# A change to a kernel

A Trainium2 kernel in raw Bass. Each change is traced through the code before it is run; then its result is given, and at the end why.

## The inputs

From the reference program:

~~~python
D_MODEL = 1024
BATCH = 1
SEQ = 256
DEPTH = 1
CONV_WIDTH = D_MODEL
CONV_K = 3
RWKV_HEAD = 64
RWKV_HEADS = D_MODEL // RWKV_HEAD
RWKV_WIDTH = RWKV_HEADS * RWKV_HEAD
DECAY_LORA = 64
AAA_LORA = 64
GATE_LORA = 160
N_EXPERTS = 32
TOP_K = 4
D_FF = D_MODEL
SWIGLU_ALPHA = 1.702
SWIGLU_LIMIT = 7.0
MOE_BLOCK = 256
NORM_EPS = 1e-5
GN_EPS = 64e-5
CONV_COLS = 3 * CONV_WIDTH
RWKV_COLS = 3 * RWKV_WIDTH + DECAY_LORA + AAA_LORA + GATE_LORA
GATE_COLS = 2 * D_MODEL
PROJ_COLS = CONV_COLS + RWKV_COLS + GATE_COLS
kernel_name = "hybrid_conv_rwkv7_moe_block"
_drawn_inputs = setup_inputs
def setup_inputs(seed: int = 0) -> dict:
    key = jax.random.key(seed)
    ks = jax.random.split(key, 24)
    L = DEPTH
    nrm = lambda k, shape, scale: jax.random.normal(k, shape, jnp.float32) * scale
    return {
        "x": nrm(ks[0], (BATCH, SEQ, D_MODEL), 1.0),
        "norm_mix_g": 1.0 + nrm(ks[1], (L, D_MODEL), 0.02),
        "w_in": nrm(ks[2], (L, D_MODEL, PROJ_COLS), D_MODEL ** -0.5),
        "conv_w": nrm(ks[3], (L, CONV_K, CONV_WIDTH), CONV_K ** -0.5),
        "shift_mu": jax.random.uniform(ks[4], (L, RWKV_COLS), jnp.float32),
        "decay_w0": jax.random.uniform(ks[5], (L, RWKV_WIDTH), jnp.float32, minval=-6.0, maxval=-1.0),
        "decay_w2": nrm(ks[6], (L, DECAY_LORA, RWKV_WIDTH), 0.1 * DECAY_LORA ** -0.5),
        "iclr_a0": nrm(ks[7], (L, RWKV_WIDTH), 0.5),
        "iclr_a2": nrm(ks[8], (L, AAA_LORA, RWKV_WIDTH), 0.1 * AAA_LORA ** -0.5),
        "gate_g2": nrm(ks[9], (L, GATE_LORA, RWKV_WIDTH), GATE_LORA ** -0.5),
        "k_k": 0.85 + nrm(ks[10], (L, RWKV_WIDTH), 0.02),
        "k_a": 1.0 + nrm(ks[11], (L, RWKV_WIDTH), 0.02),
        "r_k": nrm(ks[12], (L, RWKV_HEADS, RWKV_HEAD), 0.1),
        "ln_x_g": 1.0 + nrm(ks[13], (L, RWKV_WIDTH), 0.02),
        "ln_x_b": nrm(ks[14], (L, RWKV_WIDTH), 0.01),
        "w_out": nrm(ks[15], (L, D_MODEL, D_MODEL), D_MODEL ** -0.5),
        "norm_ffn_g": 1.0 + nrm(ks[16], (L, D_MODEL), 0.02),
        "router_w": nrm(ks[17], (L, D_MODEL, N_EXPERTS), D_MODEL ** -0.5),
        "router_b": nrm(ks[18], (L, N_EXPERTS), 0.01),
        "exp_w1": nrm(ks[19], (L, N_EXPERTS, D_MODEL, 2 * D_FF), D_MODEL ** -0.5),
        "exp_b1": nrm(ks[20], (L, N_EXPERTS, 2 * D_FF), 0.01),
        "exp_w2": nrm(ks[21], (L, N_EXPERTS, D_FF, D_MODEL), D_FF ** -0.5),
        "exp_b2": nrm(ks[22], (L, N_EXPERTS, D_MODEL), 0.01),
        "norm_final_g": 1.0 + nrm(ks[23], (D_MODEL,), 0.02),
    }
def setup_inputs(seed=0):
    import zlib
    import numpy as np
    out = dict(_drawn_inputs(seed))
    spreads = {}
    factors = {'decay_w2': 8.0,
     'k_k': 3.589,
     'k_a': 4.402,
     'ln_x_g': 3.316,
     'ln_x_b': 5.148,
     'exp_b1': 8.0,
     'exp_b2': 8.0,
     'norm_final_g': 2.9}
    for name, (base, spread) in spreads.items():
        noise = np.random.default_rng([zlib.crc32(name.encode()), seed]).standard_normal(out[name].shape)
        drawn = base * np.exp(spread * noise) if base else spread * noise
        out[name] = __import__('jax').numpy.asarray(drawn.astype(out[name].dtype))
    for name, factor in factors.items():
        out[name] = (out[name] * factor).astype(out[name].dtype)
    return out
~~~

## The kernel

This version passes the check below. Parts that the changes do not touch are left out, as marked.

~~~python
from contextlib import ExitStack
import numpy as np
import concourse.bass as bass
from concourse import mybir
ALU = mybir.AluOpType
ACT = mybir.ActivationFunctionType
F32 = mybir.dt.float32
BF16 = mybir.dt.bfloat16
I32 = mybir.dt.int32
U32 = mybir.dt.uint32
AX_X = mybir.AxisListType.X
P = 128
T = 256
D = 1024
TT = T // P
KT = D // P
HEAD = 64
E = 32
TOP = 4
CAP = 64
NORM_EPS, GN_EPS = 1e-5, 64e-5
ALPHA, LIMIT = 1.702, 7.0
KAPPA = float(np.exp(-0.5))
FAR = 1.0e4
COL_GB, COL_GC, COL_XIN = 0, D, 2 * D
COL_R, COL_K, COL_V = 3 * D, 4 * D, 5 * D
COL_LORA = 6 * D
LORA = 288
COL_GATE_CONV = COL_LORA + LORA
COL_GATE_RWKV = COL_GATE_CONV + D
CHUNK = 512
CONSTS = ["ident", "above", "above_eq", "below", "below16", "above16", "pair16", "pair32",
          "head_ones", "ones", "slot", "expert", "pick"]
C_AT = {n: i * P for i, n in enumerate(CONSTS)}
PARAMS = [("norm_mix_g", 8), ("mu_r", 8), ("mu_k", 8), ("mu_v", 8), ("mu_lora", 3), ("w0", 8), ("a0", 8),
# ... lines 36 to 40 left out
NPAR = _n
def constants():
    p, f = np.arange(P)[:, None], np.arange(P)[None, :]
    pair = lambda b: (p // (2 * b) == f // (2 * b)) & (p // b % 2 == 0) & (f // b % 2 == 1)
    same16 = p // 16 == f // 16
    m = {
        "ident": p == f, "above": f > p, "above_eq": f >= p, "below": f < p,
        "below16": (f < p) & same16, "above16": (f > p) & same16,
        "pair16": pair(16), "pair32": pair(32),
        "head_ones": p // HEAD == f // HEAD, "ones": p == p + 0 * f,
        "slot": f % CAP + 0 * p, "expert": f % E + 0 * p, "pick": (p % E == f % E) & (p < 3 * E),
    }
    return np.concatenate([np.asarray(m[n], np.float32) for n in CONSTS], axis=1)
def build(nc, x, w_in, w_out, norm_ffn_g, norm_final_g, w2, a2, g2, router_w, router_b,
          exp_w1, exp_b1, exp_w2, exp_b2, params, consts, out):
    with ExitStack() as ctx:
        def sb(name, shape, dt=F32):
            return ctx.enter_context(nc.sbuf_tensor(name, shape, dt))
        def sem(name):
            return ctx.enter_context(nc.semaphore(name))
# ... lines 61 to 65 left out
        flat = lambda i: work[:, i]
        i_XN, i_CS, i_TMP, i_GC, i_GB, i_SW, i_XI, i_BON, i_G, i_G2 = range(10)
        Y = SW
# ... lines 69 to 81 left out
        C = lambda n, w=P: cst[:, C_AT[n]:C_AT[n] + w]
        pc = lambda n, m, h=P: par[0:h, P_AT[n] + m:P_AT[n] + m + 1]
        ps = [ctx.enter_context(nc.psum_tensor(f"ps{i}", [P, 512], F32)) for i in range(8)]
# ... lines 85 to 98 left out
        late_in = sem("late_in")
        gffn_in = sem("gffn_in")
        h3_cast = sem("h3_cast")
        h3_left = sem("h3_left")
# ... lines 103 to 133 left out
        dve_h = sem("dve_h")
        act_h = sem("act_h")
        pe_h = sem("pe_h")
        rounds_in = sem("rounds_in")
        gates_copied = sem("gates_copied")
        sel_ready = sem("sel_ready")
        gathered = sem("gathered")
        gate_turned = sem("gate_turned")
        xe_ready = sem("xe_ready")
        gt_ready = sem("gt_ready")
# ... lines 144 to 149 left out
        act_turned = sem("act_turned")
        at_ready = sem("at_ready")
        y_ready = sem("y_ready")
        combined = sem("combined")
# ... lines 154 to 160 left out
        NIN = len(stream)
        stream += [(w_out, 0, CHUNK), (w_out, CHUNK, CHUNK)]
        def chunk(n):
            s = 2 * (n % 3)
            return ring[:, s:s + 2, :].rearrange("p s c -> p (s c)").rearrange("p (k c) -> p k c", k=KT)
        def chunk_in(n):
            return slot_in[2 * (n % 3)], 16 * (n // 3 + 1)
# ... lines 168 to 170 left out
        N_SHIFT = 27
        def blocks_until(n):
            last = max(i for i, blk in enumerate(blocks) if blk[0] == n)
            return last + 1 + (3 * KT if last >= N_SHIFT else 0)
        NPE, ND, NA = 18, 16, 8
        def flat_ring(i):
            return ring[:, i]
        def shifted(b):
            n, _, h = blocks[b]
            if b < 3:
                return CS[0:h, b, :]
            return (Kt, R, V)[(b - 3) // 8][:, (b - 3) % 8, :]
        SLOT = [2, 3, 11, 6, 7, 8, 9, 10, 0, 1, 4, 5]
        HB = flat(i_XN).rearrange("p (t d) -> p t d", t=TT)
        HN = flat(i_CS).rearrange("p (t d) -> p t d", t=TT)
        HNT = arr(flat(i_TMP))
# ... lines 187 to 191 left out
        b1m = flat(i_G2)[0:3 * E, 1024:2048].bitcast(BF16)
        gffn = flat(i_G)[:, 0:1024]
        gfin = flat(i_G)[:, 1024:2048]
        b2s = flat(i_BON)[:, 0:1024]
        yt = flat(i_GB)[:, 1024:2048]
        xe, glu, sig, lin = (flat(i_XI)[:, 512 * i:512 * i + 512] for i in range(4))
        actb, actT, yb, gts = (flat(i_SW)[:, 512 * i:512 * i + 512] for i in range(4))
        late = vtok[:].rearrange("p c d -> p (c d)")
        rw = late[:, 0:KT * E].rearrange("p (k e) -> p k e", k=KT)
        rb = late[:, 256:256 + E]
# ... lines 202 to 206 left out
        gw = sb("gw", [P, TT, E + 1])
        msk = sb("msk", [P, TT, E])
        rk = sb("rk", [P, TT, E + 1])
        hot = ktok[:, 512:512 + TT * TOP * E].rearrange("p (t e k) -> p t e k", t=TT, k=TOP)
        gwT = late[0:E, 512:512 + T]
        cnt = sb("cnt", [P, 8])
        rounds = sb("rounds", [P, 1], I32)
        sel = sb("sel", [P, TT, CAP], BF16)
        gsel = ktok[:, 0:T].rearrange("p (t n) -> p t n", t=TT)
        oh = sb("oh", [3 * E, CAP], BF16)
        block = ctx.enter_context(nc.Block())
        @block.sync
        def _(sp):
            for t in range(TT):
                sp.dma_start(flat(i_G2)[:, t * D:(t + 1) * D], x[0, t * P:(t + 1) * P, :]).then_inc(x_in[t], 16)
            sp.dma_start(cst[:], consts).then_inc(const_in, 16)
            sp.dma_start(par[:], params).then_inc(const_in, 16)
            for n, (w, c0, width) in enumerate(stream):
                if n >= 3:
                    sp.wait_ge(blk_done, blocks_until(n - 3))
                s, _ = chunk_in(n)
                sp.dma_start(chunk(n)[:, :, 0:width],
                             w[0].rearrange("(k p) n -> p k n", p=P)[:, :, c0:c0 + width]).then_inc(s, 16)
                if n == 2:
                    sp.dma_start(flat(i_GB)[0:64, 0:D], w2[0]).then_inc(lora_in, 16)
                    sp.dma_start(flat(i_GB)[64:128, 0:D], a2[0]).then_inc(lora_in, 16)
                    sp.dma_start(flat(i_GB)[:, D:2 * D], g2[0, 0:P]).then_inc(lora_in, 16)
                    sp.dma_start(flat(i_XI)[0:32, 0:D], g2[0, P:P + 32]).then_inc(lora_in, 16)
            def load_expert(e, it):
                for j in range(12):
                    sp.wait_ge(w_used, it * 12 + j + 1)
                    if j < 8:
                        src = exp_w1[0, bass.ds(e, 1), j * P:(j + 1) * P, :].rearrange("a p n -> p (a n)")
                        dst = ring[:, SLOT[j], :]
                    else:
                        src = exp_w2[0, bass.ds(e, 1), (j - 8) * 2 * P:(j - 7) * 2 * P, :].rearrange(
                            "a (s p) n -> p (a s) n", p=P)
                        dst = ring[:, SLOT[j], :].rearrange("p (s n) -> p s n", s=2)
                    sp.dma_start(dst, src).then_inc(expert_in[j], 16)
            with sp.Fori(0, E) as e:
                load_expert(e, e)
            sp.wait_ge(rounds_in, 1)
            n_rounds = sp.value_load(rounds[0:1, 0:1], min_val=1, max_val=4)
            with sp.If(n_rounds > 1):
                with sp.Fori(1, n_rounds) as r:
                    with sp.Fori(0, E) as e:
                        load_expert(e, r * E + e)
            with sp.Else():
                sp.nop()
            for t in range(TT):
                sp.wait_ge(out_ready, t + 1)
                sp.dma_start(out[0, t * P:(t + 1) * P, :], HB[:, t, :]).then_inc(out_done, 16)
            sp.wait_ge(out_done, 16 * TT)
        @block.tensor
        def _(pe):
# ... lines 262 to 272 left out
            def bank_free(b):
                if b < 4:
                    pe.wait_ge(xn_ready, KT)
                elif b - 4 < N_SHIFT:
                    pe.wait_ge(blk_shifted, b - 3)
                else:
                    pe.wait_ge(blk_copied, b - 3 - N_SHIFT)
            def project(b, n, c0, width):
                bank_free(b)
                s, v = chunk_in(n)
                pe.wait_ge(s, v)
                for k in range(KT):
                    last = mm(ps[b % 4][0:width, 0:T], chunk(n)[:, k, c0:c0 + width], XN[:, k, :],
                              start=k == 0, stop=k == KT - 1)
                last.then_inc(blk_done, 1)
            def head_sums(src, banks):
                for i, b in enumerate(banks):
                    last = mm(ps[b][:, :], C("head_ones"), src[:, 512 * i:512 * i + 512], start=True, stop=True)
                last.then_inc(pe_sum, 1)
# ... lines 292 to 335 left out
            def four(c, bank, lhs, rhs):
                for i in range(4):
                    last = mm(ps[4 * c + bank][:, i * P:(i + 1) * P], lhs(i), rhs(i), start=True, stop=True)
                return last
            def head(arr_, bt, c):
                rows, m0 = slice(64 * (bt % 2), 64 * (bt % 2) + 64), 4 * (bt // 2)
                return lambda i: arr_[rows, m0 + i, tok(c)]
            u = lambda arr_, c: (lambda i: U4(arr_[:, c, :], i))
            def first(bt, c):
                if bt:
                    pe.wait_ge(dve_l[c], bt * ND)
                    pe.wait_ge(act_l[c], bt * NA)
                four(c, 0, head(AA, bt, c), head(KK, bt, c))
                four(c, 1, head(KK, bt, c), head(AA, bt, c)).then_inc(pe_l[c], 1)
            def second(bt, c):
                if bt:
                    pe.wait_ge(y_taken[c], bt)
                    if not c:
                        pe.wait_ge(s_taken, bt)
                four(c, 2, head(Kt, bt, c), head(KK, bt, c))
                four(c, 3, head(Kt, bt, c), head(R, bt, c)).then_inc(pe_l[c], 1)
# ... lines 357 to 404 left out
                def product_z(c):
                    if c:
                        pe.wait_ge(s_taken, bt + 1)
                    for i in range(4):
                        z = Q4(ps[4 * c + 3], i)
                        last = mm(z, U4(mAK[:, c, :], i), vtok[:, c, hcol(i)], start=True, stop=not c)
                        if c:
                            last = mm(z, KK[rows, m0 + i, tok(1)], st[rows, m0 + i, :], start=False, stop=True)
                    last.then_inc(z_done[c], 1)
# ... lines 414 to 418 left out
                                last = nc.tensor.transpose(U4(ps[4 * c], i), U4(mE[:, c, :], i), C("ident"))
# ... lines 420 to 442 left out
                def product_u(c):
                    pe.wait_ge(z_taken[c], bt + 1)
                    for i in range(4):
                        last = mm(Q4(ps[4 * c + 3], 4 + i), U4(mE[:, c, :], i), Q4(zb[:, c, :], i), start=True, stop=True)
                    last.then_inc(u_made[c], 1)
                def product_y(c):
                    pe.wait_ge(u_taken[c], bt + 1)
                    pe.wait_ge(dve_l[c], bt * ND + 16)
                    for i in range(4):
                        o = ps[4 * c + 2][rows, i * P:(i + 1) * P]
                        mm(o, Q4(ub[:, c, :], i), U4(mRB[:, c, :], i), start=True, stop=False)
                        last = mm(o, vtok[:, c, hcol(i)], U4(mRK[:, c, :], i), start=False, stop=not c)
                        if c:
                            last = mm(o, st[rows, m0 + i, :], R[rows, m0 + i, tok(1)], start=False, stop=True)
                    last.then_inc(y_made[c], 1)
# ... lines 458 to 480 left out
            def out_product(t, half, k0, n=4):
                s, v = chunk_in(NIN + half)
                pe.wait_ge(s, v)
                for k in range(k0, k0 + n):
                    last = mm(ps[2 * t + half][:, :], Y[:, k, t * P:(t + 1) * P], chunk(NIN + half)[:, k, :],
                              start=k == 0, stop=k == KT - 1)
                return last
# ... lines 488 to 503 left out
            for t in range(TT):
                pe.wait_ge(dve_h, 2 + 2 * t)
                for k in range(KT):
                    last = nc.tensor.transpose(ps[4 + 2 * t + k // 4][:, (k % 4) * P:(k % 4) * P + P],
                                               HN[:, t, k * P:(k + 1) * P], C("ident"))
                    if k % 4 == 3:
                        last.then_inc(pe_h, 1)
            pe.wait_ge(late_in, 16 * 4)
            for t in range(TT):
                pe.wait_ge(act_h, 2 + 2 * t + 2)
                for k in range(KT):
                    last = mm(ps[t][:, 0:E], HNT[:, k, t * P:(t + 1) * P], rw[:, k, :],
                              start=k == 0, stop=k == KT - 1)
                last.then_inc(pe_h, 1)
            pe.wait_ge(dve_h, 6)
            mm(ps[7][:, 0:E], C("above"), msk[:, 0, :], start=True, stop=True)
            mm(ps[7][:, E:2 * E], C("ones"), msk[:, 0, :], start=True, stop=False)
            mm(ps[7][:, E:2 * E], C("above"), msk[:, 1, :], start=False, stop=True)
            mm(ps[7][:, 2 * E:3 * E], C("ones"), msk[:, 0, :], start=True, stop=False)
            mm(ps[7][:, 2 * E:3 * E], C("ones"), msk[:, 1, :], start=False, stop=True)
            pe.wait_ge(dve_h, 7)
            for t in range(TT):
                last = nc.tensor.transpose(ps[5][0:E, t * P:(t + 1) * P], gw[:, t, 0:E], C("ident"))
            last.then_inc(pe_h, 1)
            def gather():
                for k in range(KT):
                    for t in range(TT):
                        for s in range(3):
                            last = mm(ps[6][:, k * CAP:(k + 1) * CAP], H3[:, t, s, k * P:(k + 1) * P],
                                      sel[:, t, :], start=t + s == 0, stop=t + s == 3)
                last.then_inc(gathered, 1)
            def turn_gates():
                for t in range(TT):
                    last = nc.tensor.transpose(ps[7][:, t * P:(t + 1) * P], gsel[:, t, :], C("ident"))
                last.then_inc(gate_turned, 1)
            pe.wait_ge(gates_copied, 1)
            for t in range(TT):
                for half in range(2):
                    mm(ps[2 * t + half][:, :], gwT[:, t * P:(t + 1) * P], b2s[0:E, half * 512:half * 512 + 512],
                       start=True, stop=True)
            pe.wait_ge(sel_ready, 4)
            pe.wait_ge(h3_cast, 3 * TT)
            gather()
            turn_gates()
            n_rounds = pe.value_load(rounds[0:1, 0:1], min_val=1, max_val=4)
            with pe.Fori(0, n_rounds) as r:
                with pe.Fori(0, E) as e:
                    it = r * E + e
                    pe.wait_ge(u_free, it + 1)
                    for part in range(2):
                        for half in range(2):
                            last = mm(ps[4 + part][64 * half:64 * half + 64, :], oh[:, :],
                                      b1s[0:3 * E, part * D + half * 512:part * D + half * 512 + 512],
                                      start=True, stop=False)
                    last.then_inc(b1_used, 1)
                    pe.wait_ge(xe_ready, it + 1)
                    for k in range(8):
                        pe.wait_ge(expert_in[k], (it + 1) * 16)
                        for part in range(2):
                            for half in range(2):
                                last = mm(ps[4 + part][64 * half:64 * half + 64, :], xe[:, k * CAP:(k + 1) * CAP],
                                          ring[:, SLOT[k], part * D + half * 512:part * D + half * 512 + 512],
                                          start=False, stop=k == 7)
                        last.then_inc(w_used, 1)
                    pe.wait_ge(act_ready, it + 1)
                    for c in range(4):
                        last = nc.tensor.transpose(ps[6][:, c * P:(c + 1) * P], actb[:, c * P:(c + 1) * P], C("ident"))
                    last.then_inc(act_turned, 1)
                    pe.wait_ge(gt_ready, it + 1)
                    pe.wait_ge(at_ready, it + 1)
                    for j in range(4):
                        pe.wait_ge(expert_in[8 + j], (it + 1) * 16)
                        for i in range(2):
                            k = 2 * j + i
                            lhs = actT[:, (k % 4) * P + (k // 4) * CAP:(k % 4) * P + (k // 4) * CAP + CAP]
                            for half in range(2):
                                last = mm(ps[7][64 * half:64 * half + 64, :], lhs,
                                          ring[:, SLOT[8 + j], i * D + half * 512:i * D + half * 512 + 512],
                                          start=k == 0, stop=k == 7)
                        last.then_inc(w_used, 1)
                    pe.wait_ge(sel_ready, (it + 2) * 4)
                    gather()
                    pe.wait_ge(y_ready, it + 1)
                    for t in range(TT):
                        for half in range(2):
                            last = mm(ps[2 * t + half][:, :], gts[64 * half:64 * half + 64, t * P:(t + 1) * P],
                                      yb[64 * half:64 * half + 64, :], start=False, stop=False, skip_group_check=True)
                    last.then_inc(combined, 1)
                    turn_gates()
        @block.scalar
        def _(act):
            af = nc.scalar.activation
# ... lines 596 to 602 left out
            for k in range(KT):
                act.wait_ge(xt_done, k + 1)
                af(XN[:, k, :], ps[k % 4][:, 0:T], ACT.Copy, scale=pc("norm_mix_g", k)).then_inc(xn_ready, 1)
            act.wait_ge(dve_rms, 3)
            for b in range(N_SHIFT):
                h = blocks[b][2]
                act.wait_ge(blk_done, b + 1)
                af(shifted(b), ps[b % 4][0:h, 0:T], ACT.Copy, scale=inv[0:h, b:b + 1]).then_inc(blk_scaled, 1)
                if b == 2:
                    act.wait_ge(blk_shifted, 3)
# ... lines 613 to 618 left out
            for kind, dst in enumerate((SW, AA, G, GC, XI, GB, G1, G2)):
                for m in range(KT):
# ... lines 621 to 626 left out
                    elif kind < 6:
                        af(o, i, ACT.Copy).then_inc(blk_copied, 1)
                    else:
                        af(o, i, ACT.Sigmoid).then_inc(blk_copied, 1)
# ... lines 631 to 634 left out
                if kind == 4:
                    act.wait_ge(dve_step, 3)
                    af(flat(i_SW), flat(i_SW), ACT.Exp, scale=-KAPPA).then_inc(act_step, 1)
                    af(flat(i_TMP), flat(i_CS), ACT.Exp, scale=-KAPPA).then_inc(act_step, 1)
                    act.wait_ge(act_step, 3)
                    af(flat(i_CS), flat(i_CS), ACT.Exp, scale=KAPPA).then_inc(act_step, 1)
                    af(dec[:], dec[:], ACT.Exp, scale=-KAPPA).then_inc(act_step, 1)
            for n in range(8):
                dst = (vtok[:, 0], vtok[:, 1], btok[:], ktok[:])[n // 2][:, 512 * (n % 2):512 * (n % 2) + 512]
                act.wait_ge(pe_tok, n + 1)
                af(dst, ps[n][:, :], ACT.Copy).then_inc(act_tok, 1)
            def root(half):
                act.wait_ge(y_var, half + 1)
                af(yt, yt, ACT.Sqrt).then_inc(y_root, 1)
            act.wait_ge(dve_step, 6)
            for bt in range(4):
                if bt == 1:
                    act.wait_ge(factors_ready, 1)
                    for s in range(3):
                        act.dma_start(b1f[E * s:E * s + E, :], exp_b1[0]).then_inc(b1_in, 16)
                q, m0 = bt % 2, 4 * (bt // 2)
                rows = slice(64 * q, 64 * q + 64)
                n_pe = lambda c, k: bt * NPE + k
                def take(c, k, dst, bank):
                    act.wait_ge(pe_l[c], n_pe(c, k))
                    af(dst[:, c, :], ps[4 * c + bank][:, :], ACT.Copy).then_inc(act_l[c], 1)
                def take_z(c):
                    act.wait_ge(z_done[c], bt + 1)
                    af(zb[:, c, :], ps[4 * c + 3][:, 0:4 * HEAD], ACT.Copy).then_inc(z_taken[c], 1)
                for k, first, second in ((4, mP, mPT), (6, mA, mAT)):
                    for c in range(2):
# ... lines 666 to 670 left out
                for lv in range(3):
                    for c in range(2):
                        if lv < 2:
                            take(c, 10 + 3 * lv, mPT, 0)
                        else:
                            act.wait_ge(pe_l[c], n_pe(c, 10 + 3 * lv))
                            quarter = lambda t: t[0:64, :].rearrange("p (i n) -> p i n", i=4)[:, :, 0:64]
                            af(quarter(mPT[:, c, :]), quarter(ps[4 * c]), ACT.Copy).then_inc(act_l[c], 1)
                    if bt == 2 and lv == 0:
                        root(0)
                    if lv == 2:
                        take_z(0)
                for c in range(2):
                    if c:
                        take_z(1)
                    act.wait_ge(u_made[c], bt + 1)
                    af(ub[:, c, :], ps[4 * c + 3][:, 4 * HEAD:8 * HEAD], ACT.Copy).then_inc(u_taken[c], 1)
                    act.wait_ge(y_made[c], bt + 1)
                    af(Y[rows, m0:m0 + 4, c * P:(c + 1) * P],
                       ps[4 * c + 2][rows, :].rearrange("p (m t) -> p m t", m=4), ACT.Copy).then_inc(y_taken[c], 1)
            act.wait_ge(w_used, 8)
            for t in range(TT):
                act.dma_start(HB[:, t, :], x[0, t * P:(t + 1) * P, :]).then_inc(xres_in, 16)
            act.dma_start(rw, router_w[0].rearrange("(k p) e -> p k e", p=P)).then_inc(late_in, 16)
            act.dma_start(rb, router_b[0:1, :].partition_broadcast(P)).then_inc(late_in, 16)
            root(1)
            act.wait_ge(merged, 3)
            act.dma_start(gffn, norm_ffn_g[0:1, :].partition_broadcast(P)).then_inc(gffn_in, 16)
            act.dma_start(gfin, norm_final_g.partition_broadcast(P)).then_inc(late_in, 16)
            act.dma_start(b2s[0:E, :], exp_b2[0]).then_inc(late_in, 16)
            def root_of_squares(t, src, dst, ready, n, signal):
                act.wait_ge(ready, n)
                af(HN[:, t, :], HB[:, t, :], ACT.Square, accum_out=col[:, src + t:src + t + 1]).then_inc(act_chain, 1)
                squares[0] += 1
                act.wait_ge(act_chain, squares[0])
                af(col[:, dst + t:dst + t + 1], col[:, src + t:src + t + 1], ACT.Sqrt, scale=1.0 / D,
                   bias=col[:, 30:31]).then_inc(signal, 1)
# ... lines 708 to 710 left out
            def part(s_, t):
                if s_ == 0:
                    act.wait_ge(dve_h, 2 + 2 * t)
                else:
                    act.wait_ge(h3_left, 2 * (s_ - 1) + t + 1)
                af(H3[:, t, s_, :], HN[:, t, :] if s_ == 0 else h3tmp[t], ACT.Copy).then_inc(h3_cast, 1)
            for t in range(TT):
                for half in range(2):
                    act.wait_ge(pe_h, 2 * t + half + 1)
                    af(HNT[:, 4 * half:4 * half + 4, t * P:(t + 1) * P],
                       ps[4 + 2 * t + half][:, :].rearrange("p (k n) -> p k n", k=4), ACT.Copy).then_inc(act_h, 1)
                part(0, t)
            for t in range(TT):
                part(1, t)
            act.wait_ge(dve_h, 5)
            af(ge[:, :, 0:TOP], ge[:, :, 0:TOP], ACT.Exp).then_inc(act_h, 1)
            for t in range(TT):
                part(2, t)
            act.wait_ge(gathered, 1)
            af(xe, ps[6][:, :], ACT.Copy).then_inc(xe_ready, 1)
            act.wait_ge(rounds_in, 1)
            n_rounds = act.value_load(rounds[0:1, 0:1], min_val=1, max_val=4)
            with act.Fori(0, n_rounds) as r:
                with act.Fori(0, E) as e:
                    it = r * E + e
                    act.wait_ge(glu_ready, it + 1)
                    af(sig, glu, ACT.Sigmoid, scale=ALPHA).then_inc(sig_ready, 1)
                    act.wait_ge(act_turned, it + 1)
                    af(actT, ps[6][:, :], ACT.Copy).then_inc(at_ready, 1)
                    act.wait_ge(gathered, it + 2)
                    af(xe, ps[6][:, :], ACT.Copy).then_inc(xe_ready, 1)
            for t in range(TT):
                root_of_squares(t, 16, 20, dve_h, 8 + t, act_h)
        @block.gpsimd
        def _(pool):
            for s_ in range(2):
                for t in range(TT):
                    pool.wait_ge(h3_cast, 2 * s_ + t + 1)
                    nc.gpsimd.tensor_tensor(h3tmp[t], HN[:, t, :] if s_ == 0 else h3tmp[t], H3[:, t, s_, :],
                                            ALU.subtract).then_inc(h3_left, 1)
        @block.vector
        def _(v):
            tt, ts, stt, cp = nc.vector.tensor_tensor, nc.vector.tensor_scalar, nc.vector.scalar_tensor_tensor, nc.vector.tensor_copy
            linked = [0]
            def link(ins):
                linked[0] += 1
                ins.then_inc(dve_chain, 1)
                v.wait_ge(dve_chain, linked[0])
            def per_feature(name, n=T):
                return par[:, P_AT[name]:P_AT[name] + KT].unsqueeze(2).to_broadcast([P, KT, n])
            def root_mean(src, dst, signal):
                ts(col[:, dst:dst + 2], col[:, src:src + 2], 1.0 / D, NORM_EPS, ALU.mult, ALU.add).then_inc(signal, 1)
# ... lines 763 to 838 left out
            def factors(step):
                if step == 0:
                    link(tt(G, G, G2, ALU.mult))
                if step == 1:
                    link(tt(BON, BON, per_feature("ln_b"), ALU.add))
                if step == 2:
                    link(tt(BON, BON, G, ALU.mult))
                if step == 3:
                    link(tt(BON, BON, XI, ALU.add))
                if step == 4:
                    link(tt(G, G, per_feature("ln_g"), ALU.mult))
                    v.sem_inc(factors_ready, 1)
# ... lines 851 to 861 left out
                    link(tt(b1f[2 * E:nb, :], b1f[2 * E:nb, :], b1m[2 * E:nb, :], ALU.subtract))
                if step == 4:
                    link(cp(b1s[2 * E:nb, :], b1f[2 * E:nb, :]))
            ys = lambda half: flat(i_SW)[:, 1024 * half:1024 * half + 1024]
            def centre(half, banks):
                v.wait_ge(pe_sum, 3 + 2 * half)
                for i, b in enumerate(banks):
                    s_ = slice(512 * i, 512 * i + 512)
                    last = stt(ys(half)[:, s_], ps[b][:, :], -1.0 / HEAD, ys(half)[:, s_], ALU.mult, ALU.add)
                link(last)
                link(tt(yt, ys(half), ys(half), ALU.mult))
                v.sem_inc(y_centred, 1)
            def variance(half, banks):
                v.wait_ge(pe_sum, 4 + 2 * half)
                for i, b in enumerate(banks):
                    last = ts(yt[:, 512 * i:512 * i + 512], ps[b][:, :], 1.0 / HEAD, GN_EPS, ALU.mult, ALU.add)
                link(last)
                v.sem_inc(y_var, 1)
# ... lines 880 to 895 left out
            def mask_first(bt, c):
                v.wait_ge(pe_l[c], bt * NPE + 1)
                for dst, bank, name in ((mAT, 0, "above16"), (mA, 1, "below16"), (mL, 1, "below")):
                    tt(b4(dst[:, c, :]), b4(ps[4 * c + bank][:, :]), mask(name), ALU.mult).then_inc(dve_l[c], 1)
            def first_e(bt, c):
                if bt:
                    v.wait_ge(u_made[c], bt)
                v.wait_ge(dve_l[c], bt * ND + 1)
                tt(b4(mE[:, c, :]), b4(mAT[:, c, :]), mask("ident"), ALU.add).then_inc(dve_l[c], 1)
            def mask_second(bt, c):
                v.wait_ge(pe_l[c], bt * NPE + 2)
                if bt:
                    v.wait_ge(y_made[c], bt)
                tt(b4(mAK[:, c, :]), b4(ps[4 * c + 2][:, :]), mask("above"), ALU.mult).then_inc(dve_l[c], 1)
                tt(b4(mRK[:, c, :]), b4(ps[4 * c + 3][:, :]), mask("above_eq"), ALU.mult).then_inc(dve_l[c], 1)
# ... lines 911 to 917 left out
                def at(c, k):
                    v.wait_ge(pe_l[c], bt * NPE + k)
                def done(c, ins):
                    ins.then_inc(dve_l[c], 1)
                def own(c, k):
                    v.wait_ge(dve_l[c], bt * ND + k)
# ... lines 924 to 977 left out
            for t in range(TT):
                v.wait_ge(wout_done, t + 1)
                v.wait_ge(xres_in, 16 * TT)
                for half in range(2):
                    s_ = slice(512 * half, 512 * half + 512)
                    last = tt(HB[:, t, s_], HB[:, t, s_], ps[2 * t + half][:, :], ALU.add)
                last.then_inc(dve_h, 1)
                v.wait_ge(gffn_in, 16)
                v.wait_ge(act_h, t + 1)
                link(nc.vector.reciprocal(col[:, 14 + t:15 + t], col[:, 12 + t:13 + t]))
                stt(HN[:, t, :], HB[:, t, :], col[:, 14 + t:15 + t], gffn, ALU.mult, ALU.mult).then_inc(dve_h, 1)
            for t in range(TT):
                v.wait_ge(pe_h, 5 + t)
                link(tt(lg[:, t, :], ps[t][:, 0:E], rb, ALU.add))
                link(nc.vector.max(mx[:, t, :], lg[:, t, :]))
# ... lines 993 to 1007 left out
            link(nc.vector.tensor_reduce(gw[:, :, 0:E], hot, AX_X, ALU.add))
            link(cp(gw[:, :, E:E + 1], gw[:, :, 0:1]))
            v.sem_inc(dve_h, 1)
            v.wait_ge(pe_h, 7)
            cp(gwT, ps[5][0:E, 0:T]).then_inc(gates_copied, 1)
            link(ts(rk[:, :, 0:E], msk[:], -FAR, FAR, ALU.mult, ALU.add))
            link(tt(rk[:, :, 0:E], rk[:, :, 0:E], ps[7][:, 0:2 * E].rearrange("p (t e) -> p t e", t=TT), ALU.add))
            link(ts(rk[:, :, E:E + 1], rk[:, :, 0:1], -float(CAP), None, ALU.add))
# ... lines 1016 to 1020 left out
            v.sem_inc(rounds_in, 1)
            n_rounds = v.value_load(rounds[0:1, 0:1], min_val=1, max_val=4)
            v.sem_inc(u_free, 1)
            def select(e):
                tt(sel[:], C("slot", CAP).unsqueeze(1).to_broadcast([P, TT, CAP]),
                   rk[:, :, bass.ds(e, 1)].to_broadcast([P, TT, CAP]), ALU.is_equal).then_inc(sel_ready, 1)
                for t in range(TT):
                    ts(gsel[:, t, :], C("slot"), rk[:, t, bass.ds(e, 1)], gw[:, t, bass.ds(e, 1)],
                       ALU.is_equal, ALU.mult).then_inc(sel_ready, 1)
                ts(oh[:], C("ones", CAP)[0:3 * E], cst[0:3 * E, bass.ds(e + C_AT["pick"], 1)], None,
                   ALU.mult).then_inc(sel_ready, 1)
            select(0)
            with v.Fori(0, n_rounds) as r:
                with v.Fori(0, E) as e:
                    it = r * E + e
                    v.wait_ge(gate_turned, it + 1)
                    cp(gts[:, 0:T], ps[7][:, 0:T]).then_inc(gt_ready, 1)
                    v.wait_ge(w_used, it * 12 + 20)
                    ts(glu, ps[4][:, :], LIMIT, None, ALU.min).then_inc(glu_ready, 1)
                    ts(lin, ps[5][:, :], LIMIT, -LIMIT, ALU.min, ALU.max).then_inc(u_free, 1)
                    v.wait_ge(u_free, it + 2)
                    v.wait_ge(glu_ready, it + 1)
                    stt(lin, lin, 1.0, glu, ALU.add, ALU.mult).then_inc(lin_ready, 1)
                    v.wait_ge(sig_ready, it + 1)
                    v.wait_ge(lin_ready, it + 1)
                    tt(actb, lin, sig, ALU.mult).then_inc(act_ready, 1)
                    select(e + 1)
                    v.wait_ge(w_used, it * 12 + 24)
                    cp(yb, ps[7][:, :]).then_inc(y_ready, 1)
                v.wait_ge(sel_ready, (r + 1) * (4 * E) + 4)
                ts(rk[:], rk[:], -float(CAP), None, ALU.add).then_inc(round_ready, 1)
                v.wait_ge(round_ready, r + 1)
            v.wait_ge(combined, n_rounds * E)
            for t in range(TT):
                for half in range(2):
                    s_ = slice(512 * half, 512 * half + 512)
                    last = tt(HB[:, t, s_], HB[:, t, s_], ps[2 * t + half][:, :], ALU.add)
                last.then_inc(dve_h, 1)
            for t in range(TT):
                v.wait_ge(act_h, 8 + t)
                link(nc.vector.reciprocal(col[:, 22 + t:23 + t], col[:, 20 + t:21 + t]))
                stt(HB[:, t, :], HB[:, t, :], col[:, 22 + t:23 + t], gfin, ALU.mult, ALU.mult).then_inc(out_ready, 1)
_DIRECT = ["x", "w_in", "w_out", "norm_ffn_g", "norm_final_g", "decay_w2", "iclr_a2", "gate_g2", "router_w",
           "router_b", "exp_w1", "exp_b1", "exp_w2", "exp_b2"]
def kernel(**inputs):
# ... lines 1066 to 1072 left out
    one = lambda n: np.asarray(inputs[n]).reshape(-1)
# ... lines 1074 to 1077 left out
    args = [nc.dram_tensor(f"in_{n}", a.shape, mybir.dt.from_np(a.dtype), kind="ExternalInput").ap()
            for n, a in arrays.items()]
    args.append(nc.dram_tensor("out_0", (1, T, D), F32, kind="ExternalOutput").ap())
# ... lines 1081 to 1084 left out
~~~

## The check

Each version is built for the chip and then run in the instruction-level simulator with its race detector on. The run must end, and the outputs must be finite and agree with the reference within bounds. A version can fail by a data race, a semaphore race, a deadlock, NaN or inf, wrong values, a read of memory that it has not written, or a refusal by the build. The simulator fills memory that was never written with NaN and refuses most reads of bytes that still belong to an earlier tile.

## Change 1, to the kernel above

~~~diff
--- before.py
+++ after.py
@@ -135,7 +135,13 @@
         act_h = sem("act_h")
         pe_h = sem("pe_h")
         rounds_in = sem("rounds_in")
-        gates_copied = sem("gates_copied")
+        b2_in = sem("b2_in")
+        b1_split = sem("b1_split")
+        b2_split = sem("b2_split")
+        b2_used = sem("b2_used")
+        oh_ready = sem("oh_ready")
+        gsel_ready = sem("gsel_ready")
+        outs_zeroed = sem("outs_zeroed")
         sel_ready = sem("sel_ready")
         gathered = sem("gathered")
         gate_turned = sem("gate_turned")
@@ -192,10 +198,13 @@
         b1m = flat(i_G2)[0:3 * E, 1024:2048].bitcast(BF16)
         gffn = flat(i_G)[:, 0:1024]
         gfin = flat(i_G)[:, 1024:2048]
-        b2s = flat(i_BON)[:, 0:1024]
+        b2f = flat(i_XI)[0:3 * E, 0:1024]
+        b2s = flat(i_G2)[0:3 * E, 1024:1536].bitcast(BF16)
+        b2m = flat(i_G2)[0:3 * E, 1536:2048].bitcast(BF16)
         yt = flat(i_GB)[:, 1024:2048]
         xe, glu, sig, lin = (flat(i_XI)[:, 512 * i:512 * i + 512] for i in range(4))
-        actb, actT, yb, gts = (flat(i_SW)[:, 512 * i:512 * i + 512] for i in range(4))
+        actb, actT, yb = (flat(i_SW)[:, 512 * i:512 * i + 512] for i in range(3))
+        gts = flat(i_SW)[:, 1536:1536 + T]
         late = vtok[:].rearrange("p c d -> p (c d)")
         rw = late[:, 0:KT * E].rearrange("p (k e) -> p k e", k=KT)
         rb = late[:, 256:256 + E]
@@ -208,7 +217,6 @@
         msk = sb("msk", [P, TT, E])
         rk = sb("rk", [P, TT, E + 1])
         hot = ktok[:, 512:512 + TT * TOP * E].rearrange("p (t e k) -> p t e k", t=TT, k=TOP)
-        gwT = late[0:E, 512:512 + T]
         cnt = sb("cnt", [P, 8])
         rounds = sb("rounds", [P, 1], I32)
         sel = sb("sel", [P, TT, CAP], BF16)
@@ -508,7 +516,7 @@
                                                HN[:, t, k * P:(k + 1) * P], C("ident"))
                     if k % 4 == 3:
                         last.then_inc(pe_h, 1)
-            pe.wait_ge(late_in, 16 * 4)
+            pe.wait_ge(late_in, 16 * 3)
             for t in range(TT):
                 pe.wait_ge(act_h, 2 + 2 * t + 2)
                 for k in range(KT):
@@ -520,11 +528,7 @@
             mm(ps[7][:, E:2 * E], C("ones"), msk[:, 0, :], start=True, stop=False)
             mm(ps[7][:, E:2 * E], C("above"), msk[:, 1, :], start=False, stop=True)
             mm(ps[7][:, 2 * E:3 * E], C("ones"), msk[:, 0, :], start=True, stop=False)
-            mm(ps[7][:, 2 * E:3 * E], C("ones"), msk[:, 1, :], start=False, stop=True)
-            pe.wait_ge(dve_h, 7)
-            for t in range(TT):
-                last = nc.tensor.transpose(ps[5][0:E, t * P:(t + 1) * P], gw[:, t, 0:E], C("ident"))
-            last.then_inc(pe_h, 1)
+            mm(ps[7][:, 2 * E:3 * E], C("ones"), msk[:, 1, :], start=False, stop=True).then_inc(pe_h, 1)
             def gather():
                 for k in range(KT):
                     for t in range(TT):
@@ -532,24 +536,28 @@
                             last = mm(ps[6][:, k * CAP:(k + 1) * CAP], H3[:, t, s, k * P:(k + 1) * P],
                                       sel[:, t, :], start=t + s == 0, stop=t + s == 3)
                 last.then_inc(gathered, 1)
-            def turn_gates():
+            def combine(count):
+                pe.wait_ge(y_ready, count)
                 for t in range(TT):
-                    last = nc.tensor.transpose(ps[7][:, t * P:(t + 1) * P], gsel[:, t, :], C("ident"))
-                last.then_inc(gate_turned, 1)
-            pe.wait_ge(gates_copied, 1)
-            for t in range(TT):
-                for half in range(2):
-                    mm(ps[2 * t + half][:, :], gwT[:, t * P:(t + 1) * P], b2s[0:E, half * 512:half * 512 + 512],
-                       start=True, stop=True)
-            pe.wait_ge(sel_ready, 4)
+                    for half in range(2):
+                        last = mm(ps[2 * t + half][:, :], gts[64 * half:64 * half + 64, t * P:(t + 1) * P],
+                                  yb[64 * half:64 * half + 64, :], start=False, stop=False, skip_group_check=True)
+                last.then_inc(combined, 1)
+            pe.wait_ge(y_ready, 1)
+            pe.wait_ge(gt_ready, 1)
+            zeros = yb.bitcast(BF16)
+            for i in range(4):
+                last = mm(ps[i][:, :], zeros[:, 0:P], zeros[:, 0:512], start=True, stop=True)
+            last.then_inc(outs_zeroed, 1)
+            pe.wait_ge(sel_ready, 1)
             pe.wait_ge(h3_cast, 3 * TT)
             gather()
-            turn_gates()
             n_rounds = pe.value_load(rounds[0:1, 0:1], min_val=1, max_val=4)
             with pe.Fori(0, n_rounds) as r:
                 with pe.Fori(0, E) as e:
                     it = r * E + e
                     pe.wait_ge(u_free, it + 1)
+                    pe.wait_ge(oh_ready, it + 1)
                     for part in range(2):
                         for half in range(2):
                             last = mm(ps[4 + part][64 * half:64 * half + 64, :], oh[:, :],
@@ -565,11 +573,22 @@
                                           ring[:, SLOT[k], part * D + half * 512:part * D + half * 512 + 512],
                                           start=False, stop=k == 7)
                         last.then_inc(w_used, 1)
+                    combine(it + 1)
+                    pe.wait_ge(sel_ready, it + 2)
+                    gather()
                     pe.wait_ge(act_ready, it + 1)
                     for c in range(4):
-                        last = nc.tensor.transpose(ps[6][:, c * P:(c + 1) * P], actb[:, c * P:(c + 1) * P], C("ident"))
+                        last = nc.tensor.transpose(ps[4][:, c * P:(c + 1) * P], actb[:, c * P:(c + 1) * P], C("ident"))
                     last.then_inc(act_turned, 1)
-                    pe.wait_ge(gt_ready, it + 1)
+                    pe.wait_ge(gsel_ready, (it + 1) * 2)
+                    for t in range(TT):
+                        last = nc.tensor.transpose(ps[7][:, t * P:(t + 1) * P], gsel[:, t, :], C("ident"))
+                    last.then_inc(gate_turned, 1)
+                    pe.wait_ge(gt_ready, it + 2)
+                    for half in range(2):
+                        last = mm(ps[7][64 * half:64 * half + 64, :], oh[:, :], b2s[:, half * 512:half * 512 + 512],
+                                  start=True, stop=False)
+                    last.then_inc(b2_used, 1)
                     pe.wait_ge(at_ready, it + 1)
                     for j in range(4):
                         pe.wait_ge(expert_in[8 + j], (it + 1) * 16)
@@ -579,17 +598,9 @@
                             for half in range(2):
                                 last = mm(ps[7][64 * half:64 * half + 64, :], lhs,
                                           ring[:, SLOT[8 + j], i * D + half * 512:i * D + half * 512 + 512],
-                                          start=k == 0, stop=k == 7)
+                                          start=False, stop=k == 7)
                         last.then_inc(w_used, 1)
-                    pe.wait_ge(sel_ready, (it + 2) * 4)
-                    gather()
-                    pe.wait_ge(y_ready, it + 1)
-                    for t in range(TT):
-                        for half in range(2):
-                            last = mm(ps[2 * t + half][:, :], gts[64 * half:64 * half + 64, t * P:(t + 1) * P],
-                                      yb[64 * half:64 * half + 64, :], start=False, stop=False, skip_group_check=True)
-                    last.then_inc(combined, 1)
-                    turn_gates()
+            combine(n_rounds * E + 1)
         @block.scalar
         def _(act):
             af = nc.scalar.activation
@@ -652,6 +663,10 @@
                     act.wait_ge(factors_ready, 1)
                     for s in range(3):
                         act.dma_start(b1f[E * s:E * s + E, :], exp_b1[0]).then_inc(b1_in, 16)
+                if bt == 2:
+                    act.wait_ge(b1_split, 1)
+                    for s in range(3):
+                        act.dma_start(b2f[E * s:E * s + E, :], exp_b2[0]).then_inc(b2_in, 16)
                 q, m0 = bt % 2, 4 * (bt // 2)
                 rows = slice(64 * q, 64 * q + 64)
                 n_pe = lambda c, k: bt * NPE + k
@@ -697,7 +712,6 @@
             act.wait_ge(merged, 3)
             act.dma_start(gffn, norm_ffn_g[0:1, :].partition_broadcast(P)).then_inc(gffn_in, 16)
             act.dma_start(gfin, norm_final_g.partition_broadcast(P)).then_inc(late_in, 16)
-            act.dma_start(b2s[0:E, :], exp_b2[0]).then_inc(late_in, 16)
             def root_of_squares(t, src, dst, ready, n, signal):
                 act.wait_ge(ready, n)
                 af(HN[:, t, :], HB[:, t, :], ACT.Square, accum_out=col[:, src + t:src + t + 1]).then_inc(act_chain, 1)
@@ -726,6 +740,7 @@
             af(ge[:, :, 0:TOP], ge[:, :, 0:TOP], ACT.Exp).then_inc(act_h, 1)
             for t in range(TT):
                 part(2, t)
+            act.wait_ge(b2_split, 6)
             act.wait_ge(gathered, 1)
             af(xe, ps[6][:, :], ACT.Copy).then_inc(xe_ready, 1)
             act.wait_ge(rounds_in, 1)
@@ -735,14 +750,28 @@
                     it = r * E + e
                     act.wait_ge(glu_ready, it + 1)
                     af(sig, glu, ACT.Sigmoid, scale=ALPHA).then_inc(sig_ready, 1)
-                    act.wait_ge(act_turned, it + 1)
-                    af(actT, ps[6][:, :], ACT.Copy).then_inc(at_ready, 1)
                     act.wait_ge(gathered, it + 2)
                     af(xe, ps[6][:, :], ACT.Copy).then_inc(xe_ready, 1)
+                    act.wait_ge(act_turned, it + 1)
+                    af(actT, ps[4][:, :], ACT.Copy).then_inc(at_ready, 1)
             for t in range(TT):
                 root_of_squares(t, 16, 20, dve_h, 8 + t, act_h)
         @block.gpsimd
         def _(pool):
+            nb = 3 * E
+            pool.wait_ge(b2_in, 48)
+            nc.gpsimd.tensor_copy(b2s, b2f).then_inc(b2_split, 1)
+            pool.wait_ge(b2_split, 1)
+            nc.gpsimd.tensor_tensor(b2f, b2f, b2s, ALU.subtract).then_inc(b2_split, 1)
+            pool.wait_ge(b2_split, 2)
+            nc.gpsimd.tensor_copy(b2m, b2f).then_inc(b2_split, 1)
+            pool.wait_ge(b2_split, 3)
+            nc.gpsimd.tensor_tensor(b2f[2 * E:nb, :], b2f[2 * E:nb, :], b2m[2 * E:nb, :], ALU.subtract).then_inc(b2_split, 1)
+            pool.wait_ge(b2_split, 4)
+            nc.gpsimd.tensor_copy(b2s[E:2 * E, :], b2m[E:2 * E, :]).then_inc(b2_split, 1)
+            pool.wait_ge(b2_split, 5)
+            nc.gpsimd.tensor_copy(b2s[2 * E:nb, :], b2f[2 * E:nb, :]).then_inc(b2_split, 1)
+            pool.wait_ge(b2_split, 6)
             for s_ in range(2):
                 for t in range(TT):
                     pool.wait_ge(h3_cast, 2 * s_ + t + 1)
@@ -862,6 +891,7 @@
                     link(tt(b1f[2 * E:nb, :], b1f[2 * E:nb, :], b1m[2 * E:nb, :], ALU.subtract))
                 if step == 4:
                     link(cp(b1s[2 * E:nb, :], b1f[2 * E:nb, :]))
+                    v.sem_inc(b1_split, 1)
             ys = lambda half: flat(i_SW)[:, 1024 * half:1024 * half + 1024]
             def centre(half, banks):
                 v.wait_ge(pe_sum, 3 + 2 * half)
@@ -1008,8 +1038,9 @@
             link(nc.vector.tensor_reduce(gw[:, :, 0:E], hot, AX_X, ALU.add))
             link(cp(gw[:, :, E:E + 1], gw[:, :, 0:1]))
             v.sem_inc(dve_h, 1)
+            nc.vector.memset(yb, 0.0).then_inc(y_ready, 1)
+            nc.vector.memset(gts, 0.0).then_inc(gt_ready, 1)
             v.wait_ge(pe_h, 7)
-            cp(gwT, ps[5][0:E, 0:T]).then_inc(gates_copied, 1)
             link(ts(rk[:, :, 0:E], msk[:], -FAR, FAR, ALU.mult, ALU.add))
             link(tt(rk[:, :, 0:E], rk[:, :, 0:E], ps[7][:, 0:2 * E].rearrange("p (t e) -> p t e", t=TT), ALU.add))
             link(ts(rk[:, :, E:E + 1], rk[:, :, 0:1], -float(CAP), None, ALU.add))
@@ -1021,20 +1052,24 @@
             v.sem_inc(rounds_in, 1)
             n_rounds = v.value_load(rounds[0:1, 0:1], min_val=1, max_val=4)
             v.sem_inc(u_free, 1)
-            def select(e):
+            def pick_rows(e):
                 tt(sel[:], C("slot", CAP).unsqueeze(1).to_broadcast([P, TT, CAP]),
                    rk[:, :, bass.ds(e, 1)].to_broadcast([P, TT, CAP]), ALU.is_equal).then_inc(sel_ready, 1)
+            def pick_gates(e):
                 for t in range(TT):
                     ts(gsel[:, t, :], C("slot"), rk[:, t, bass.ds(e, 1)], gw[:, t, bass.ds(e, 1)],
-                       ALU.is_equal, ALU.mult).then_inc(sel_ready, 1)
+                       ALU.is_equal, ALU.mult).then_inc(gsel_ready, 1)
+            def pick_bias(e):
                 ts(oh[:], C("ones", CAP)[0:3 * E], cst[0:3 * E, bass.ds(e + C_AT["pick"], 1)], None,
-                   ALU.mult).then_inc(sel_ready, 1)
-            select(0)
+                   ALU.mult).then_inc(oh_ready, 1)
+            pick_rows(0)
+            pick_gates(0)
+            pick_bias(0)
             with v.Fori(0, n_rounds) as r:
                 with v.Fori(0, E) as e:
                     it = r * E + e
-                    v.wait_ge(gate_turned, it + 1)
-                    cp(gts[:, 0:T], ps[7][:, 0:T]).then_inc(gt_ready, 1)
+                    v.wait_ge(gathered, it + 1)
+                    pick_rows(e + 1)
                     v.wait_ge(w_used, it * 12 + 20)
                     ts(glu, ps[4][:, :], LIMIT, None, ALU.min).then_inc(glu_ready, 1)
                     ts(lin, ps[5][:, :], LIMIT, -LIMIT, ALU.min, ALU.max).then_inc(u_free, 1)
@@ -1044,13 +1079,19 @@
                     v.wait_ge(sig_ready, it + 1)
                     v.wait_ge(lin_ready, it + 1)
                     tt(actb, lin, sig, ALU.mult).then_inc(act_ready, 1)
-                    select(e + 1)
+                    v.wait_ge(gate_turned, it + 1)
+                    v.wait_ge(combined, it + 1)
+                    cp(gts, ps[7][:, 0:T]).then_inc(gt_ready, 1)
+                    pick_gates(e + 1)
+                    v.wait_ge(b2_used, it + 1)
+                    pick_bias(e + 1)
                     v.wait_ge(w_used, it * 12 + 24)
                     cp(yb, ps[7][:, :]).then_inc(y_ready, 1)
-                v.wait_ge(sel_ready, (r + 1) * (4 * E) + 4)
+                v.wait_ge(sel_ready, (r + 1) * E + 1)
+                v.wait_ge(gsel_ready, (r + 1) * (2 * E) + 2)
                 ts(rk[:], rk[:], -float(CAP), None, ALU.add).then_inc(round_ready, 1)
                 v.wait_ge(round_ready, r + 1)
-            v.wait_ge(combined, n_rounds * E)
+            v.wait_ge(combined, n_rounds * E + 1)
             for t in range(TT):
                 for half in range(2):
                     s_ = slice(512 * half, 512 * half + 512)
~~~

### Trace

1. The hunks, in order.
 - Semaphores: `gates_copied` goes; `b2_in`, `b1_split`, `b2_split`, `b2_used`, `oh_ready`, `gsel_ready`, `outs_zeroed` come.
 - Views: `b2f` on XI [96,1024] fp32; `b2s`, `b2m` on G2 columns 1024:1536 and 1536:2048 as bf16; `gts` 256 wide; `gwT` gone.
 - PE prologue: `late_in` 48; `pe_h` 7 on the last rank matmul; `combine(count)`; zero matmuls into ps0..3; `sel_ready` 1.
 - PE loop: combine and gather move ahead of `act_ready`; actb turns into ps4; gates turn in ps7; b2 bias opens ps7; a last `combine` follows.
 - ACT: b2 DMAs at bt 2, old b2 DMA gone, wait on `b2_split`, xe before actT.
 - Pool: six split instructions.
 - DVE: `b1_split`, two memsets, `select` cut in three, new order and final counts.

2. Counts in the prologue. `late_in` has rw, rb and gfin left, so 3 × 16 = 48. `pe_h` gets 4 from transposes, 2 from logits, 1 from ranks: 7, and DVE's `v.wait_ge(pe_h, 7)` now waits for exactly the ps7 matmuls it reads. `dve_h` 7 is no longer awaited by PE, but its increment stays, so the closing waits at 8 and 9 keep their meaning.

3. Is the b2 split legal and right? All operands are SBUF, so Pool may touch them. b2s takes the high part of 96 rows; b2f becomes the rest; b2m its bf16; rows 64:96 lose b2m; then b2s rows 32:64 take the middle and 64:96 the low part. `pick` is one where p%32 == e%32 for p < 96, so `oh` sums the three parts. The Trainium skill's GPSIMD page says consecutive Pool instructions are no barrier between cores; each step here waits for `b2_split` 1, 2, 3, 4, 5, 6. `b2_in` 48 is the full total of its three DMAs.

4. Who else owns those bytes? XI is read by `tt(BON, BON, XI, ALU.add)`, linked before `factors_ready`, which ACT awaits at bt 1. b2s and b2m lie on b1m; `v.sem_inc(b1_split, 1)` follows a linked step 4, hence every b1m read. b2f's DMA waits for it. Afterwards xe overwrites XI 0:512 only past `act.wait_ge(b2_split, 6)`, and glu (512:1024) only after `w_used` 20, which PE reaches past `xe_ready`. PE's first read of b2s is past the same `xe_ready` 1. The views b1f and b1s and any unseen reader in merge are left out and are not judged.

5. Can ACT's `act.wait_ge(b1_split, 1)` at bt 2 hang? It needs DVE to finish split step 4 without ACT's bt 2 copies. The b1 DMAs are issued at bt 1, so the data can be there; the call site of split_b1 is left out. This stays open, without evidence of a cycle.

6. The zero start. DVE memsets yb (SW 1024:1536) and gts (1536:1792) after both `wout_done` waits, so Y's readers are done. Any other aliases of the Y view in the lines left out are not judged. PE waits `y_ready` 1 and `gt_ready` 1; `yb.bitcast(BF16)` is [128,1024], and 0:P and 0:512 fit. ps0 and ps1 logits were read by linked instructions before, and ps2 and ps3 before that. The PSUM page says a start matmul clears the bank's bits and sets those it writes; 128 partitions × 512 columns cover each bank, so later `start=False` adds.

7. Trip it=0. PE: `u_free` 1, `oh_ready` 1, b1 bias to ps4/ps5, `xe_ready` 1, eight weight steps bring `w_used` to 20 (the earlier 12 included). `combine(1)` needs `y_ready` 1, the memset, and adds zero. `sel_ready` 2 comes from `pick_rows(1)`, which DVE issues after `gathered` 1, so sel is no longer being read. gather writes ps6, whose old value ACT copied before `xe_ready` 1. DVE takes glu and lin, ACT sig, then `act_ready` 1. PE turns actb into ps4: glu's read is covered by that wait. Gates: `gsel_ready` 2, transposes to ps7, `gate_turned` 1. DVE also has `combined` 1, copies gts, `gt_ready` 2. PE then opens ps7 with b2, `b2_used` 1, and waits `at_ready` 1, which needs `gathered` 2 and `act_turned` 1, both given. `w_used` 24, yb copied, `y_ready` 2. No cycle.

8. Trip it=40 (r=1, e=8). PE needs `y_ready` 41 and holds gts from trip 39, matching yb of 39. DVE rewrites gts only after `combined` 41 and yb later still. ps7 transposes come after `y_ready` 41, so the yb read of ps7 is over. Next ps4 bias comes after `at_ready` 41, ps5 after `u_free` 42. oh is rewritten after `b2_used` 41, past both bias products. gsel is rewritten after `gate_turned` 41.

9. Does xe get overwritten under its matmuls? ACT's copy waits `gathered` it+2, incremented by a matmul behind the weight products; the TensorE page states matmuls complete in program order. actT is rewritten only after `act_turned`, behind the last trip's products.

10. Bank pairs alive together include: DVE on ps4/5 with PE on 0..3 and 6; ACT on ps6 with PE on ps4 or ps7; ACT on ps4 with PE on ps7; DVE reads ps7 while PE stands at `gt_ready`. None of these pairs shares a bank.

11. Round end. `sel_ready` is 1+32 per round, `gsel_ready` 2+64: the waits (r+1)*E+1 and (r+1)*2E+2 are exact. Column 32 holds rk column 0 minus 64 and gw column 0, so trip e=31 prepares next round's expert 0 before `rk` drops. The final `combine(n_rounds*E+1)` meets y_ready 32n+1, and DVE waits `combined` 32n+1.

12. Value check. Formerly gates @ b2 was added once; now each slot's y carries b2 and is scaled by its gate. Four rounds of 64 slots can hold all 256 tokens, and empty slots have gate 0 with finite yb. The ps7 start per half clears its own quadrants, so stale gates do not leak.

13. Weighing: no fault follows from the printed lines. The riskiest new access is the gts rewrite against the delayed combine, closed by `v.wait_ge(combined, it + 1)`. The residual risk is the unseen split_b1 call site and the unseen aliases of SW. The forecast is a pass.

Verdict before the run: it passes the check (chance of passing: 82 in 100).

### Result

The version passed the check. It also gave the right result on a Trainium2 chip.

## Why change 1 passed

A near version failed with a data race:

~~~text
RaceCondition: Serialization hazard (Pool instruction with Q7 core 0 reading SBUF partitions 32-47 then Pool instruction with Q7 core 2 reading SBUF partitions 32-47): the earlier instruction is Pool instruction #10 and engine Pool is only synchronized with Pool instructions through #9 when the current instruction issues; two Q7 cores both reading, or both writing, the same 16 SBUF partitions at the same time can corrupt data and hang the Pool engine (seen on trn2 hardware). Make the Pool engine wait for the earlier instruction's completion before it issues the current one.
Earlier instruction:
[cut]
~~~

From that version to this one:

~~~diff
--- before.py
+++ after.py
@@ -529,6 +529,5 @@
             mm(ps[7][:, E:2 * E], C("above"), msk[:, 1, :], start=False, stop=True)
             mm(ps[7][:, 2 * E:3 * E], C("ones"), msk[:, 0, :], start=True, stop=False)
-            mm(ps[7][:, 2 * E:3 * E], C("ones"), msk[:, 1, :], start=False, stop=True)
-            pe.sem_inc(pe_h, 1)
+            mm(ps[7][:, 2 * E:3 * E], C("ones"), msk[:, 1, :], start=False, stop=True).then_inc(pe_h, 1)
             def gather():
                 for k in range(KT):
@@ -742,5 +741,5 @@
             for t in range(TT):
                 part(2, t)
-            act.wait_ge(b2_split, 5)
+            act.wait_ge(b2_split, 6)
             act.wait_ge(gathered, 1)
             af(xe, ps[6][:, :], ACT.Copy).then_inc(xe_ready, 1)
@@ -769,7 +768,9 @@
             pool.wait_ge(b2_split, 3)
             nc.gpsimd.tensor_tensor(b2f[2 * E:nb, :], b2f[2 * E:nb, :], b2m[2 * E:nb, :], ALU.subtract).then_inc(b2_split, 1)
-            nc.gpsimd.tensor_copy(b2s[E:2 * E, :], b2m[E:2 * E, :])
             pool.wait_ge(b2_split, 4)
+            nc.gpsimd.tensor_copy(b2s[E:2 * E, :], b2m[E:2 * E, :]).then_inc(b2_split, 1)
+            pool.wait_ge(b2_split, 5)
             nc.gpsimd.tensor_copy(b2s[2 * E:nb, :], b2f[2 * E:nb, :]).then_inc(b2_split, 1)
+            pool.wait_ge(b2_split, 6)
             for s_ in range(2):
                 for t in range(TT):
~~~

The tightest place is the Pool split. `b2s[E:2 * E, :]` starts at partition 32, while the `h3tmp[t]` subtractions that follow are likely full-height operands starting at 0. Counted from the operand's start, core 0 reads partitions 32-47 in the first and core 2 reads them in the second. In the near version that copy had no increment. `pool.wait_ge(b2_split, 4)` before the next copy counted only the earlier four instructions, and no Pool wait stood before the h3 loop. The message names core 0 then core 2 on partitions 32-47. Of the split's instructions only the start-32 copy gives core 0 those partitions; the later one is likely the first h3 subtraction.

Here that copy increments `b2_split` to 5, `pool.wait_ge(b2_split, 5)` holds the next copy, and `pool.wait_ge(b2_split, 6)` holds the h3 loop, covering the start-64 copy too. ACT's `act.wait_ge(b2_split, 6)` now includes all six writes before `xe_ready`, which PE awaits before reading `b2s`.

The rule on two cores reading the same 16 partitions comes from the message. The GPSIMD page supplies the related one: consecutive Pool instructions are no barrier between cores. The rotated combine holds through `v.wait_ge(combined, it + 1)` before `gts` is rewritten.

The trace in hindsight. Step 3 decided it by recounting the `b2_split` waits 1 to 6, including the one ahead of the h3 loop; it did not name the different start partitions or the read-with-read hazard. Recounted and sound: `late_in` 16 × 3, `pe_h` 4 + 2 + 1, `w_used` 20, trip 40's `y_ready` 41, and the totals 32n + 1. Step 5 left the split_b1 call site open; the passing run shows that no deadlock arises there. Steps 4 and 6 left aliases of XI, G2 and SW open; the simulator reported no race on them, and the chip run gave the right result.

To carry over. When Pool instructions with different start partitions are added in sequence, check that Pool has waited for each one's completion before it issues a later instruction in which another Q7 core reads, or writes, the same 16 partitions, even when both only read and even when the next one belongs to older code.
